# A change to a kernel

A Trainium2 kernel in raw Bass. Each change is traced through the code before it is run; then its result is given, and at the end why.

## The inputs

From the reference program:

~~~python
D_MODEL = 2048
BATCH = 1
SEQ = 256
DEPTH = 1
CHUNK = 64
D_PLE = 256
FOX_HEAD_DIM = 64
FOX_WIDTH = D_MODEL // 2
FOX_HEADS = FOX_WIDTH // FOX_HEAD_DIM
Q_BLOCK = 128
SSD_HEAD_DIM = 64
SSD_WIDTH = D_MODEL // 2
SSD_HEADS = SSD_WIDTH // SSD_HEAD_DIM
SSD_GROUPS = 2
SSD_STATE = 128
SSD_CONV = 4
SSD_CONV_DIM = SSD_WIDTH + 2 * SSD_GROUPS * SSD_STATE
MIX_WIDTH = FOX_WIDTH + SSD_WIDTH
IN_SPLITS = [
    FOX_WIDTH,
    FOX_WIDTH,
    FOX_WIDTH,
    FOX_HEADS,
    SSD_WIDTH,
    SSD_GROUPS * SSD_STATE,
    SSD_GROUPS * SSD_STATE,
    SSD_WIDTH,
    SSD_HEADS,
]
IN_COLS = int(sum(IN_SPLITS))
D_FF = 5632
FFN_CONV = 3
EPS = 1e-6
kernel_name = "hybrid_fox_ssd_convffn_ple"
_drawn_inputs = setup_inputs
def setup_inputs(seed: int = 0) -> dict:
    key = jax.random.key(seed)
    ks = jax.random.split(key, 24)
    f32 = jnp.float32
    def nrm(k, shape, scale):
        return jax.random.normal(k, shape, f32) * scale
    def gain(k, shape):
        return 1.0 + 0.05 * jax.random.normal(k, shape, f32)
    dt0 = jnp.exp(jax.random.uniform(ks[8], (DEPTH, SSD_HEADS), f32,
                                     np.log(1e-3).astype(np.float32), np.log(1e-1).astype(np.float32)))
    dt_bias = dt0 + jnp.log(-jnp.expm1(-dt0))
    return {
        "x": jax.random.normal(ks[0], (BATCH, SEQ, D_MODEL), f32),
        "p": jax.random.normal(ks[1], (DEPTH, BATCH, SEQ, D_PLE), f32),
        "mix_norm_w": gain(ks[2], (DEPTH, D_MODEL)),
        "w_in": nrm(ks[3], (DEPTH, D_MODEL, IN_COLS), D_MODEL ** -0.5),
        "fox_forget_bias": jax.random.uniform(ks[4], (DEPTH, FOX_HEADS), f32, 1.0, 4.0),
        "ssd_conv_w": nrm(ks[5], (DEPTH, SSD_CONV, SSD_CONV_DIM), SSD_CONV ** -0.5),
        "ssd_conv_b": nrm(ks[6], (DEPTH, SSD_CONV_DIM), 0.02),
        "ssd_dt_bias": dt_bias,
        "ssd_A_log": jnp.log(jax.random.uniform(ks[7], (DEPTH, SSD_HEADS), f32, 1.0, 16.0)),
        "ssd_D": gain(ks[9], (DEPTH, SSD_HEADS)),
        "ssd_norm_w": gain(ks[10], (DEPTH, SSD_WIDTH)),
        "w_out": nrm(ks[11], (DEPTH, MIX_WIDTH, D_MODEL), MIX_WIDTH ** -0.5),
        "ffn_norm_w": gain(ks[12], (DEPTH, D_MODEL)),
        "w_gate_up": nrm(ks[13], (DEPTH, D_MODEL, 2 * D_FF), D_MODEL ** -0.5),
        "ffn_conv_w": nrm(ks[14], (DEPTH, FFN_CONV, D_FF), FFN_CONV ** -0.5),
        "ffn_conv_b": nrm(ks[15], (DEPTH, D_FF), 0.02),
        "w_down": nrm(ks[16], (DEPTH, D_FF, D_MODEL), D_FF ** -0.5),
        "ple_norm_w": gain(ks[17], (DEPTH, D_MODEL)),
        "w_ple_gate": nrm(ks[18], (DEPTH, D_MODEL, D_MODEL), D_MODEL ** -0.5),
        "w_ple_proj": nrm(ks[19], (DEPTH, D_PLE, D_MODEL), D_PLE ** -0.5),
        "final_norm_w": gain(ks[20], (D_MODEL,)),
    }
def setup_inputs(seed=0):
    import zlib
    import numpy as np
    out = dict(_drawn_inputs(seed))
    spreads = {}
    factors = {'ssd_conv_b': 3.428, 'ffn_conv_b': 6.964, 'ple_norm_w': 8.0}
    for name, (base, spread) in spreads.items():
        noise = np.random.default_rng([zlib.crc32(name.encode()), seed]).standard_normal(out[name].shape)
        drawn = base * np.exp(spread * noise) if base else spread * noise
        out[name] = __import__('jax').numpy.asarray(drawn.astype(out[name].dtype))
    for name, factor in factors.items():
        out[name] = (out[name] * factor).astype(out[name].dtype)
    return out
~~~

## The kernel

This version passes the check below. Parts that the changes do not touch are left out, as marked.

~~~python
from contextlib import ExitStack
import concourse.bass as bass
from concourse import mybir
F32 = mybir.dt.float32
F32R = mybir.dt.float32r
BF16 = mybir.dt.bfloat16
ALU = mybir.AluOpType
ACT = mybir.ActivationFunctionType
AX_X = mybir.AxisListType.X
P = 128
EPS = 1e-6
MASKED = -1e30
# ... lines 13 to 15 left out
MT = COLS // P
# ... lines 17 to 20 left out
def build(nc, x, p, mix_norm_w, w_in, fox_forget_bias, ssd_conv_w, ssd_conv_b, ssd_dt_bias, ssd_A_log,
          ssd_D, ssd_norm_w, w_out, ffn_norm_w, w_gate_up, ffn_conv_w, ffn_conv_b, w_down, ple_norm_w,
          w_ple_gate, w_ple_proj, final_norm_w, out):
    _, T, D = x.shape
    TT = T // P
    KD = D // P
    DP = p.shape[3]
    H = fox_forget_bias.shape[1]
# ... lines 29 to 32 left out
    GN = (CW - W) // 2
    G = GN // P
# ... lines 35 to 37 left out
    KC = ssd_conv_w.shape[1]
# ... lines 39 to 69 left out
    OUT_SETS, DOWN_SETS = (SET_B, SET_A, SET_C, SET_D), (SET_C, SET_A, SET_B, SET_D)
# ... lines 71 to 93 left out
    with ctx:
        def sb(name, shape, dt=F32):
            return ctx.enter_context(nc.sbuf_tensor(name, shape, dt))
        def sem(name):
            return ctx.enter_context(nc.semaphore(name))
# ... lines 99 to 103 left out
        ident = sb("ident", [P, P])
# ... lines 105 to 117 left out
        top = [0]
        def at(name, shape, dt=F32, offset=None):
            size = 4 if dt != BF16 else 2
            for n in shape[1:]:
                size *= n
            offset = top[0] if offset is None else offset
            top[0] = max(top[0], (offset + size + 31) // 32 * 32)
# ... lines 125 to 130 stand in the diff
        probT_hi, probT_lo = (at(f"probT_{n}", [P, 2, 3 * P], F32R, offset=(24 + 3 * i) * K1) for i, n in enumerate(("hi", "lo")))
        y_part = at("y_part", [HD, 2, T], offset=30 * K1)
        v_parts = at("v_parts", [P, TT, H, 2 * HD], F32R, offset=40 * K1)
        xdt = at("xdt", [P, TT, W], offset=32 * K1)
        xdt_parts = at("xdt_parts", [P, TT, H, 2 * HD], F32R, offset=40 * K1)
        zT = at("zT", [P, WT, T], offset=32 * K1)
        y_foxT = at("y_foxT", [P, WT, T], offset=56 * K1)
        xsT = at("xsT", [P, WT, T], offset=64 * K1)
        bcT = at("bcT", [P, 2 * G, T], offset=72 * K1)
        cbT = at("cbT", [P, G, 3 * P], offset=76 * K1)
        conv_in = at("conv_in", [P, 2, T + 4])
        conv_out = at("conv_out", [P, 2, 2, T])
        prob = at("prob", [P, 2, 3 * P])
        mT = at("mT", [P, 2, 3 * P])
# ... lines 145 to 156 stand in the diff
        neg_max = at("neg_max", [P, H, TT])
        row_sum = at("row_sum", [P, H, TT])
        row_inv = at("row_inv", [P, H, TT])
        y_sum = at("y_sum", [P, T])
        y_rms = y_sum
        x_squares = at("x_squares", [P, D], offset=0)
        ptok = at("ptok", [P, TT, DP], offset=56 * K1)
# ... lines 164 to 170 stand in the diff
        idle_in = at("idle_in", [P, COLS], BF16, offset=72 * K1)
        mixHi, mixLo = at("mixHi", [P, KD, T], F32R, 0), at("mixLo", [P, KD, T], F32R, 16 * K1)
        act_parts = at("act_parts", [P, FT, 2, T], F32R, 0)
        actHi, actLo = act_parts[:, :, 0, :], act_parts[:, :, 1, :]
        top[0] = 8 * FT * T
        gate_in = at("gate_in", [P, 2, 2, T + 4])
        gate_out = at("gate_out", [P, 2, T])
        silu_g = at("silu_g", [P, 2, T])
        up = at("up", [P, 2, T])
        gate_x = at("gate_x", [P, TT, COLS], offset=16 * K1)
        pg_sig = at("pg_sig", [P, TT, COLS], offset=20 * K1)
        gain_fin = at("gain_fin", [P, D], offset=24 * K1)
        squares = at("squares", [P, COLS], offset=32 * K1)
        out_ssq = at("out_ssq", [P, TT, NDN], offset=34 * K1)
        last_hi, last_lo = (at(n, [P, KP - 1, CHUNK], F32R, offset=36 * K1 + 4 * CHUNK * (KP - 1) * i)
                            for i, n in enumerate(("last_hi", "last_lo")))
        out_sum, out_root, out_rms = (at(n, [P, TT], offset=34 * K1 + 128 * (i + 1))
                                      for i, n in enumerate(("out_sum", "out_root", "out_rms")))
        unread = at("unread", [P, 1], offset=34 * K1 + 512)
        ps = ctx.enter_context(nc.psum_tensor("ps", [P, 8, 512], F32))
# ... lines 191 to 199 left out
        w_landed = [sem(f"w_landed{s}") for s in range(RING)]
        w_hi_made, w_lo_made, w_used = sem("w_hi_made"), sem("w_lo_made"), sem("w_used")
        gain_landed, gain_turned, gain_copied = sem("gain_landed"), sem("gain_turned"), sem("gain_copied")
        par_landed, p_landed = sem("par_landed"), sem("p_landed")
        tables_loaded, idle_in_made = sem("tables_loaded"), sem("idle_in_made")
        x_landed = [sem(f"x_landed{j}") for j in range(len(X_PIECES))]
        fd_landed, small_landed, alog_landed = sem("fd_landed"), sem("small_landed"), sem("alog_landed")
        pool_step, consts_made, masks_made = sem("pool_step"), sem("consts_made"), sem("masks_made")
        par_turned, par_copied, p_turned, p_hi_made, p_lo_made = map(
            sem, ("par_turned", "par_copied", "p_turned", "p_hi_made", "p_lo_made"))
        x_turned, x_new = sem("x_turned"), sem("x_new")
        h_hi_made, h_lo_made = sem("h_hi_made"), sem("h_lo_made")
        x_squared, x_summed, root_made, rms_col_made, rms_spread, rms_made = map(
            sem, ("x_squared", "x_summed", "root_made", "rms_col_made", "rms_spread", "rms_made"))
        rms_placed = sem("rms_placed")
        dve_evac = sem("dve_evac")
        part_made, part_added, part_used, conv_first = map(sem, ("part_made", "part_added", "part_used", "conv_first"))
        conv_step, silu_made = sem("conv_step"), sem("silu_made")
        xs_turned, xdt_made, xdt_hi_made, xdt_lo_made = map(sem, ("xs_turned", "xdt_made", "xdt_hi_made", "xdt_lo_made"))
        cb_ready, cb_copied = sem("cb_ready"), sem("cb_copied")
        wfd_hi_made, wfd_lo_made, fd_ready, fd_step, fd_abs, fd_exp, a_exp = map(
            sem, ("wfd_hi_made", "wfd_lo_made", "fd_ready", "fd_step", "fd_abs", "fd_exp", "a_exp"))
# ... lines 222 to 233 stand in the diff
        ffn_part, ffn_step, ffn_silu, ffn_act, ffn_hi, ffn_lo = map(
            sem, ("ffn_part", "ffn_step", "ffn_silu", "ffn_act", "ffn_hi", "ffn_lo"))
        ffn_out, ffn_gain, gain_fin_landed, stored = map(sem, ("ffn_out", "ffn_gain", "gain_fin_landed", "stored"))
        gate_first, ple_sig, ple_mul, out_added, out_squared, out_gained = map(
            sem, ("gate_first", "ple_sig", "ple_mul", "out_added", "out_squared", "out_gained"))
        out_sum_made, out_root_made, out_rms_made = map(sem, ("out_sum_made", "out_root_made", "out_rms_made"))
        out_final, out_final_act = sem("out_final"), sem("out_final_act")
        block = ctx.enter_context(nc.Block())
        def load_chunk(sp, n, src, q=0):
            if n >= RING:
                sp.wait_ge(w_lo_made, n + RING * q - RING + 1)
            sp.dma_start(w_raw[:, n % RING, :].rearrange("p (a c) -> p a c", a=src.shape[1]), src).then_inc(w_landed[n % RING], 16)
        def load_unit_chunk(sp, n, src, q=0):
            if n >= RING:
                sp.wait_ge(w_lo_made, n + RING * q - RING + 1)
            for a in range(2):
                sp.dma_start(w_raw[:, n % RING, a * COLS:(a + 1) * COLS].rearrange("p (b c) -> p b c", b=2),
                             src[:, a, :, :]).then_inc(w_landed[n % RING], 16)
# ... lines 252 to 266 left out
        def make_lo(dve, n, q=0):
            dve.wait_ge(w_hi_made, n + RING * q + 1)
            hi, lo = parts(n)
            dve.tensor_tensor(lo, w_raw[:, n % RING, :], hi, ALU.subtract).then_inc(w_lo_made, 1)
# ... lines 271 to 273 left out
        def multiply(pe, n, opHi, opLo, tiles, bank_of, q=0, between=None):
            pe.wait_ge(w_lo_made, n + RING * q + 1)
            s = n % RING
            for i, (k, m, start, stop) in enumerate(tiles):
                if between and i == len(tiles) // 2:
                    between()
                dst = ps[:, bank_of[m // 2], (m % 2) * T:(m % 2) * T + T]
# ... lines 281 to 285 left out
        def multiply_wide(pe, n, both_of, bank_of, first, last, q=0):
            pe.wait_ge(w_lo_made, n + RING * q + 1)
            tiles = CHUNK // P
            for i in range(tiles):
                k, m = divmod(i, len(bank_of))
                both = both_of(k)
# ... lines 292 to 300 left out
        def turned_x(norm, k):
            if norm == 0:
                bank, turn = X_BANKS[(k // 2) % len(X_BANKS)], k // 2
            else:
                bank = (OUT_SETS, DOWN_SETS)[norm - 1][k // MT][k % MT // 2]
                turn = KD // 2 + NDN * (norm - 1) + k // MT
            return ps[:, bank, k % 2 * T:(k % 2 + 1) * T], turn + 1
        def multiply_group(pe, n, g, c, only=(0, 1), between=None):
# ... lines 309 to 317 left out
            for i, (kk, t) in enumerate(order):
# ... lines 319 to 321 left out
                dst = ps[:, g.banks[t], :]
# ... lines 323 to 435 left out
        S_BANKS = (0, 1, 7)
        TURN_BANK, SPARE_BANK = 6, 7
        X_BANKS = (0, 1, 6, 7)
        XS_BANKS = (0, 1, 6, 7)
        groups = {g.name: g for g in in_groups + out_groups}
        s_bank = lambda h: S_BANKS[h % 3]
        @block.sync
        def _(sp):
# ... lines 444 to 453 left out
            sp.dma_start(bias_tok[:, 0:H], fox_forget_bias[0:1, :].to_broadcast([P, H])).then_inc(small_landed, 16)
            sp.dma_start(bias_tok[:, H:2 * H], ssd_dt_bias[0:1, :].to_broadcast([P, H])).then_inc(small_landed, 16)
            sp.dma_start(a_tok[:, H:2 * H], ssd_A_log[0:1, :].to_broadcast([P, H])).then_inc(alog_landed, 16)
            sp.dma_start(d_all[:, :], ssd_D[0:1, :].to_broadcast([P, H])).then_inc(small_landed, 16)
            load_chunk(sp, RING + 1, chunk_of(*front[RING + 1]))
            def param_rows(dst_tile, at_row, src, n):
                sp.dma_start(par_rows[at_row:at_row + n, dst_tile, :], as_rows(src)).then_inc(par_landed, 16)
            row = 0
# ... lines 462 to 490 left out
            for i, (g, c) in enumerate(tail):
                load_chunk(sp, n_ple + i, chunk_of(g, c))
                if i == RING:
                    sp.dma_start(gain_fin[:, :], final_norm_w.rearrange("(a n) -> a n", a=1).to_broadcast([P, D])).then_inc(gain_fin_landed, 16)
# ... lines 495 to 503 left out
        def _(pool):
            steps = [0]
            def link(ins):
                steps[0] += 1
                ins.then_inc(pool_step, 1)
            def linked():
                pool.wait_ge(pool_step, steps[0])
            def select(dst, src, keep, fill, base, per_partition, per_column, n):
                return pool.affine_select(out=dst, in_=src, compare_op=keep, fill=fill, base=base,
                                          pattern=[[per_column, n]], channel_multiplier=per_partition)
            pool.memset(a_tok[:, 0:H], 1.0).then_inc(consts_made, 1)
            link(pool.memset(ident[:, :], 0.0))
# ... lines 516 to 522 stand in the diff
            pool.memset(ones[:, :], 1.0).then_inc(consts_made, 1)
            link(select(sel_f[:, :], sel_f[:, :], ALU.not_equal, 1.0, 0, 1, -1, 2 * H))
            linked()
# ... lines 526 to 539 stand in the diff
                if b > 0:
                    linked()
                link(pool.tensor_tensor(sq[:, :, :] if b > 0 else sumsq[:, :, :], pair, pair, ALU.mult))
                if b > 0:
                    linked()
                    link(pool.tensor_tensor(sumsq[:, :, :], sumsq[:, :, :], sq[:, :, :], ALU.add))
            linked()
            pool.tensor_tensor(sumsq[:, 0, :], sumsq[:, 0, :], sumsq[:, 1, :], ALU.add).then_inc(y_squared, 1)
        @block.tensor
        def _(pe):
# ... lines 550 to 556 left out
            pe.transpose(ps[:, 4, 0:KD], mix_rows[:, :], ident[0:KD, 0:KD]).then_inc(gain_turned, 1)
# ... lines 558 to 597 left out
            def spread_placed(norm, bank):
                pe.wait_ge(rms_placed, TT)
                pe.matmul(ps[:, bank, 0:T], ones[:, :], sumsq[:, 0, :], start=True, stop=True,
                          skip_group_check=True).then_inc(rms_spread, 1)
# ... lines 602 to 630 left out
            def turn_falls():
                pe.wait_ge(falls_made, 1)
                for t in range(TT):
                    mm = pe.transpose(ps[0:2 * H, SPARE_BANK, T + t * P:T + (t + 1) * P], fdt[:, 5, t, :], ident[:, :])
                mm.then_inc(falls_turned, 1)
            def cums():
                pe.wait_ge(cum_made, 1)
                for t in range(TT):
                    mm = pe.transpose(ps[:, SPARE_BANK, P + t * 2 * H:P + (t + 1) * 2 * H],
                                      cum[:, t * P:(t + 1) * P], ident[0:2 * H, 0:2 * H])
                mm.then_inc(cum_turned, 1)
            def cb(g):
                if g == 0:
                    pe.wait_ge(silu_made, 2)
                    pe.wait_ge(dt_copied, 2)
                else:
                    pe.wait_ge(cb_copied, g)
                for s, l0, width, dst in ((0, 0, T, 0), (1, P, P, T)):
# ... lines 649 to 659 stand in the diff
                if 2 <= i < H + 2:
                    h = i - 2
                    pe.wait_ge(prob_normed, 2 * h + 2)
                    if h >= 1:
                        pe.wait_ge(prob_lo_made, h)
                    for b in range(3):
                        mm = pe.transpose(ps[:, TURN_BANK, b * P:(b + 1) * P], prob[:, h % 2, b * P:(b + 1) * P], ident[:, :])
                    mm.then_inc(prob_turned, 1)
                if i >= 3:
# ... lines 669 to 674 left out
                    for n, (probs, width, t) in enumerate(VALUE_ORDER):
                        a, b, dst = ((0, T, 0), (T, 3 * P, P))[t]
                        mm = pe.matmul(ps[0:width, s_bank(h + 1), dst:T], v_parts[:, t, h, 0:width], probs[:, h % 2, a:b],
                                       start=n == 0, stop=n >= 2, skip_group_check=True)
                    mm.then_inc(o_ready, 1)
                if i < H:
                    h = i
                    bank = s_bank(h)
# ... lines 683 to 688 stand in the diff
                        pe.wait_ge(y_made, h - 3)
                    keys = (kE, kO)[h % 2]
                    pe.matmul(ps[:, bank, 0:P], qT[:, h // 2, 0:P], keys[:, h // 2, 0:P],
# ... lines 692 to 716 stand in the diff
                    pe.wait_ge(par_copied, 1)
                    pe.wait_ge(p_lo_made, 1)
                else:
                    pe.wait_ge(fd_copied, 1)
                    pe.wait_ge(cb_copied, G)
                for t in range(TT):
                    for j in range(WT // 2):
                        mm = pe.transpose(ps[:, XS_BANKS[TT * half + t], j * P:(j + 1) * P],
                                          xsT[:, WT // 2 * half + j, t * P:(t + 1) * P], ident[:, :])
                    mm.then_inc(xs_turned, 1)
            def gate_norm():
                pe.wait_ge(y_squared, 1)
                pe.wait_ge(y_made, H)
                pe.matmul(ps[:, SPARE_BANK, 0:T], ones[:, :], sumsq[:, 0, :], start=True, stop=True).then_inc(y_sums_made, 1)
            steps = dict(turn_par=turn_par, stats0=stats0, fd=fd, turn_fd=turn_fd, turn_falls=turn_falls, cums=cums, cb=cb, fox=fox,
                         ssd=ssd, turn_xs=turn_xs, gate_norm=gate_norm, turn_out=turn_out)
            for n, (g, c) in enumerate(front):
# ... lines 734 to 774 left out
            for g in range(NDN):
                n0 = n_down + g * KDN
                def chunk(j):
# ... lines 778 to 781 left out
                    for kk, t in order:
                        a, b = (o_[:, 2 * j + kk, t * P:(t + 1) * P] for o_ in (actHi, actLo))
                        hi, lo = (w[:, n % RING, kk * COLS:(kk + 1) * COLS] for w in (w_hi, w_lo))
                        dst = ps[:, DOWN_SETS[g][t], :]
# ... lines 786 to 819 left out
        def _(act):
# ... lines 821 to 833 left out
            def root_x(norm):
# ... lines 835 to 839 left out
                act.activation(root[:, T:T + TT], x_sum[:, norm, :], ACT.Sqrt, bias=eps[:, :], scale=1.0 / D).then_inc(root_made, 1)
            def conv_silu(u):
                act.wait_ge(conv_step, CONV_STEPS * (u + 1))
                dst = bcT[:, 2 * u:2 * u + 2, :] if u < 2 else xsT[:, 2 * (u - 2):2 * (u - 2) + 2, :]
                act.activation(dst, conv_out[:, u % 2, :, :], ACT.Silu).then_inc(silu_made, 1)
            def leave_v(g):
# ... lines 846 to 848 left out
                for t in range(TT):
                    act.activation(v_parts[:, t, heads, 0:HD], ps[:, g.banks[t], :].rearrange("p (h d) -> p h d", d=HD),
                                   ACT.Copy, scale=rms_col[:, t:t + 1]).then_inc(v_hi_made, 1)
# ... lines 852 to 861 left out
            def conv_first_tap(u):
# ... lines 863 to 865 left out
                for e in range(2):
                    ch = conv_channel(u) + e
                    act.activation(conv_out[:, u % 2, e, :], conv_in[:, e, 4:4 + T], ACT.Identity, bias=par_cb[:, ch:ch + 1],
                                   scale=par_cw[KC - 1][:, ch:ch + 1]).then_inc(conv_first, 1)
# ... lines 870 to 886 left out
            def fd():
# ... lines 888 to 890 left out
                act.activation(fdt[:, 2, :, :], fdt[:, 1, :, :], ACT.Exp, scale=-1.0).then_inc(fd_exp, 1)
                act.wait_ge(alog_landed, 16)
                act.activation(a_tok[:, H:2 * H], a_tok[:, H:2 * H], ACT.Exp).then_inc(a_exp, 1)
            def fox(i):
# ... lines 895 to 900 left out
                if i >= 3:
# ... lines 902 to 905 left out
                    copy(y_part[:, h % 2, :], ps[HD:2 * HD, s_bank(h + 1), 0:T]).then_inc(y_part_made, 1)
                if i < H:
# ... lines 908 to 911 left out
                    for t, (a, b) in enumerate(((0, P), (P, 3 * P))):
                        act.activation(prob[:, h % 2, a:b], ps[:, s_bank(h), a:b], ACT.Exp,
                                       bias=neg_max[:, h, t:t + 1], accum_out=row_sum[:, h, t:t + 1]).then_inc(prob_made, 1)
            def ssd(i):
                if 1 <= i < H + 1:
                    h = i - 1
                    act.wait_ge(m_made, h + 1)
                    if h >= 2:
                        act.wait_ge(yo_ready, h - 1)
                    copy(mT_hi[:, h % 2, :], mT[:, h % 2, :]).then_inc(m_hi_made, 1)
                if i >= 2:
                    h = i - 2
                    act.wait_ge(yo_ready, h + 1)
                    if h >= 2:
                        act.wait_ge(y_summed, h - 1)
# ... lines 927 to 939 stand in the diff
                copy(mixHi[:, 2 * b:2 * b + 2, :], y_foxT[:, 2 * b:2 * b + 2, :]).then_inc(mix_hi_made, 1)
            def gate_norm():
                act.wait_ge(y_sums_made, 1)
                act.activation(root[:, 0:T], ps[:, SPARE_BANK, 0:T], ACT.Sqrt, bias=eps[:, :], scale=1.0 / W).then_inc(y_root_made, 1)
            def split_ssd(b):
                act.wait_ge(y_normed, 2 * b + 2)
                copy(mixHi[:, WT + 2 * b:WT + 2 * b + 2, :], xsT[:, 2 * b:2 * b + 2, :]).then_inc(mix_hi_made, 1)
            def leave_out(i):
# ... lines 948 to 985 left out
            def ffn_unit_hi(u):
                act.wait_ge(ffn_act, u + 1)
                dst = actHi[:, 2 * u:2 * u + 2, :] if isinstance(u, int) else actHi[:, bass.ds(u * 2, 2), :]
                copy(dst, gate_out[:, :, :]).then_inc(ffn_hi, 1)
# ... lines 990 to 1028 left out
            def ple_sigmoid(i, only=(0, 1)):
                for t in only:
# ... lines 1031 to 1037 left out
                    act.activation(pg_sig[:, t, :], ps[:, GATE_BANKS[i % 2][t], :], ACT.Sigmoid,
                                   scale=rms_col[:, t:t + 1]).then_inc(ple_sig, 1)
# ... lines 1040 to 1059 left out
            for t in range(TT):
# ... lines 1061 to 1065 left out
                act.activation(out_root[:, t:t + 1], out_sum[:, t:t + 1], ACT.Sqrt, bias=eps[:, :], scale=1.0 / D).then_inc(out_root_made, 1)
# ... lines 1067 to 1074 left out
        def _(dve):
            def make_h(norm, k, gain):
                dve.wait_ge(h_hi_made, norm * KD + k // 2 * 2 + 2)
                dve.scalar_tensor_tensor(hLo[:, k, :], turned_x(norm, k)[0], gain[:, k:k + 1], hHi[:, k, :],
                                         ALU.mult, ALU.subtract).then_inc(h_lo_made, 1)
            def add_columns(i, banks):
                for t in range(TT):
                    cols = xtok[:, t, i * COLS:(i + 1) * COLS]
                    dve.tensor_tensor(cols, ps[:, banks[t], :], cols, ALU.add).then_inc(x_new, 1)
# ... lines 1084 to 1089 left out
            def place_rms(norm):
                dve.wait_ge(rms_col_made, norm + 1)
                for t in range(TT):
                    dve.tensor_scalar(sumsq[:, 0, t * P:(t + 1) * P], ident[:, :], rms_col[:, t:t + 1], None,
                                      ALU.mult).then_inc(rms_placed, 1)
# ... lines 1095 to 1101 left out
            def conv_taps(u, a, b):
                dve.wait_ge(conv_first, 2 * u + 2)
                for back in range(a, b):
                    for e in range(2):
                        dst, src = conv_out[:, u % 2, e, :], conv_in[:, e, 4 - back:4 - back + T]
# ... lines 1107 to 1109 left out
                        dve.scalar_tensor_tensor(dst, src, par_cw[KC - 1 - back][:, ch:ch + 1], dst,
                                                 ALU.mult, ALU.add).then_inc(conv_step, 1)
            def leave_q0():
                dve.wait_ge(w_used, done["q0"] + 1)
                for b in range(2):
                    ins = dve.scalar_tensor_tensor(qT[:, 2 * b:2 * b + 2, :], pair(groups["q0"].banks[b]), HD ** -0.5,
                                                   rms[:, :, :], ALU.mult, ALU.mult)
                ins.then_inc(dve_evac, 1)
            def take_part(g):
                i = wide_names.index(g.name)
                part, half = part_of(g), "ab".index(g.name[-1])
                dve.wait_ge(part_made, i + 1)
                dve.tensor_tensor(part[:, :, :], ps[:, g.banks[0]:g.banks[0] + 2, 0:T], part[:, :, :], ALU.add).then_inc(part_added, 1)
                dve.wait_ge(part_added, i + 1)
# ... lines 1124 to 1130 stand in the diff
                    dve.wait_ge(conv_step, CONV_STEPS * i + 1)
                    return
                k = MT * int(g.name[1]) + 2 * half
                if g.name[0] == "q":
                    ins = dve.scalar_tensor_tensor(qT[:, k:k + 2, :], part[:, :, :], HD ** -0.5, rms[:, :, :], ALU.mult, ALU.mult)
                elif g.name[0] == "k":
                    for keys, a in ((kE, 0), (kO, P // 2)):
                        r = slice(a, a + P // 2)
                        ins = dve.tensor_tensor(keys[r, k:k + 2, :], part[r, :, :], rms[r, :, :], ALU.mult)
                else:
                    ins = dve.tensor_tensor(zT[:, k:k + 2, :], part[:, :, :], rms[:, :, :], ALU.mult)
                ins.then_inc(z_scaled if g.name[0] == "z" else part_used, 1)
            def stats0():
                dve.wait_ge(p_hi_made, 1)
                dve.tensor_tensor(pLo[:, :, :], pair(0), pHi[:, :, :], ALU.subtract).then_inc(p_lo_made, 1)
                copy_rms(0, SPARE_BANK)
            fd_count = [0]
            by_tok = lambda i: fdt[:, i, :, :]
            def link(ins):
                fd_count[0] += 1
                ins.then_inc(fd_step, 1)
                dve.wait_ge(fd_step, fd_count[0])
# ... lines 1153 to 1164 left out
            def softplus():
                dve.wait_ge(fd_exp, 1)
                link(dve.tensor_scalar(by_tok(3), by_tok(2), 2.0, None, ALU.add))
                link(dve.reciprocal(by_tok(3), by_tok(3)))
                link(dve.tensor_tensor(by_tok(3), by_tok(2), by_tok(3), ALU.mult))
                link(dve.tensor_tensor(by_tok(4), by_tok(3), by_tok(3), ALU.mult))
                link(dve.tensor_scalar(by_tok(1), by_tok(4), 1.0 / 15, None, ALU.mult))
                for n in (13, 11, 9, 7, 5, 3):
                    link(dve.scalar_tensor_tensor(by_tok(1), by_tok(1), 1.0 / n, by_tok(4), ALU.add, ALU.mult))
                link(dve.scalar_tensor_tensor(by_tok(1), by_tok(1), 1.0, by_tok(3), ALU.add, ALU.mult))
                link(dve.tensor_scalar(by_tok(4), by_tok(0), 0.0, None, ALU.max))
                dve.scalar_tensor_tensor(dt_tok[:, :, :], by_tok(1), 2.0, by_tok(4), ALU.mult, ALU.add).then_inc(dt_copied, 1)
                dve.wait_ge(dt_copied, 1)
                dve.wait_ge(a_exp, 1)
                dve.wait_ge(consts_made, 4)
                dve.scalar_tensor_tensor(by_tok(5), dt_tok[:, :, :], -1.0, a_tok[:, :].unsqueeze(1).to_broadcast([P, TT, 2 * H]),
# ... lines 1181 to 1206 stand in the diff
                dve.tensor_scalar(ncum_tok[:, :, :], turned, -1.0, None, ALU.mult).then_inc(dt_copied, 1)
# ... lines 1208 to 1218 stand in the diff
                for t in range(TT):
                    dve.wait_ge(v_hi_made, TT * half + t + 1)
                    dve.scalar_tensor_tensor(v_parts[:, t, heads, HD:2 * HD], ps[:, g.banks[t], :].rearrange("p (h d) -> p h d", d=HD),
                                             rms_col[:, t:t + 1], v_parts[:, t, heads, 0:HD],
                                             ALU.mult, ALU.subtract).then_inc(v_lo_made, 1)
            def fox(i):
                if i < H:
                    h = i
                    dve.wait_ge(s_ready, h + 1)
                    for t, (a, b) in enumerate(((0, P), (P, 3 * P))):
                        dve.reduce_max(neg_max[:, h, t:t + 1], ps[:, s_bank(h), a:b], AX_X, negate=True).then_inc(max_made, 1)
                if 1 <= i < H + 1:
# ... lines 1231 to 1234 left out
                    for t, (a, b) in enumerate(((0, P), (P, 3 * P))):
                        dve.tensor_scalar(prob[:, h % 2, a:b], prob[:, h % 2, a:b], row_inv[:, h, t:t + 1], None,
                                          ALU.mult).then_inc(prob_normed, 1)
                if 2 <= i < H + 2:
                    h = i - 2
                    dve.wait_ge(prob_hi_made, h + 1)
                    dve.tensor_tensor(probT_lo[:, h % 2, :], ps[:, TURN_BANK, 0:3 * P], probT_hi[:, h % 2, :],
                                      ALU.subtract).then_inc(prob_lo_made, 1)
                if i >= 3:
# ... lines 1244 to 1246 left out
                    dve.tensor_tensor(y_foxT[at_:at_ + HD, h // 2, :], ps[0:HD, s_bank(h + 1), 0:T], y_part[:, h % 2, :],
                                      ALU.add).then_inc(y_made, 1)
            def ssd(i):
                if 1 <= i < H + 1:
                    h = i - 1
                    dve.wait_ge(m_hi_made, h + 1)
                    dve.tensor_tensor(mT_lo[:, h % 2, :], mT[:, h % 2, :], mT_hi[:, h % 2, :], ALU.subtract).then_inc(m_lo_made, 1)
                if i >= 2:
                    h = i - 2
                    rows_ = slice((h % 2) * HD, (h % 2 + 1) * HD)
                    dve.wait_ge(yo_part_made, h + 1)
                    if h >= 1:
                        dve.wait_ge(ys_made, h)
                    dve.tensor_tensor(y_sum[rows_, :], ps[0:HD, s_bank(h), 0:T], y_part[:, h % 2, :], ALU.add).then_inc(y_summed, 1)
                if i < H:
                    h = i
# ... lines 1263 to 1269 stand in the diff
                    dve.wait_ge(y_summed, h + 1)
                    head = xsT[rows_, h // 2, :]
                    dve.scalar_tensor_tensor(head, head, d_all[rows_, h:h + 1], y_sum[rows_, :], ALU.mult, ALU.add).then_inc(ys_made, 1)
            def turn_xs(half):
                heads = slice(half * H // 2, (half + 1) * H // 2)
                h0 = H + half * (H // 2)
                by_head = lambda t: t.rearrange("p (h d) -> p h d", d=HD)
                cols = slice(half * COLS, (half + 1) * COLS)
                for t in range(TT):
                    i = TT * half + t
                    dve.wait_ge(xs_turned, i + 1)
                    if i == 0:
                        dve.wait_ge(dt_copied, 1)
                    dve.tensor_tensor(by_head(xdt[:, t, cols]), by_head(ps[:, XS_BANKS[i], :]),
                                      dt_tok[:, t, h0:h0 + H // 2].unsqueeze(2).to_broadcast([P, H // 2, HD]),
                                      ALU.mult).then_inc(xdt_made, 1)
                for t in range(TT):
                    dve.wait_ge(xdt_hi_made, TT * half + t + 1)
                    dve.tensor_tensor(xdt_parts[:, t, heads, HD:2 * HD], by_head(xdt[:, t, cols]), xdt_parts[:, t, heads, 0:HD],
                                      ALU.subtract).then_inc(xdt_lo_made, 1)
            def split_fox(b):
                dve.wait_ge(mix_hi_made, b + 1)
                dve.tensor_tensor(mixLo[:, 2 * b:2 * b + 2, :], y_foxT[:, 2 * b:2 * b + 2, :], mixHi[:, 2 * b:2 * b + 2, :],
                                  ALU.subtract).then_inc(mix_lo_made, 1)
            def gate_mul(half):
                dve.wait_ge(ys_made, H)
                dve.wait_ge(z_made, 2 * half + 2)
                tiles = slice(MT * half, MT * (half + 1))
                dve.tensor_tensor(xsT[:, tiles, :], xsT[:, tiles, :], zT[:, tiles, :], ALU.mult).then_inc(gated, 1)
# ... lines 1299 to 1301 left out
            def scale_ssd(b):
                dve.wait_ge(y_rms_made, 1)
                for k in (2 * b, 2 * b + 1):
                    dve.scalar_tensor_tensor(xsT[:, k, :], xsT[:, k, :], par_ssdn[:, k:k + 1], y_rms[:, :],
                                             ALU.mult, ALU.mult).then_inc(y_normed, 1)
            def split_ssd(b):
                dve.wait_ge(mix_hi_made, WT // 2 + b + 1)
                dve.tensor_tensor(mixLo[:, WT + 2 * b:WT + 2 * b + 2, :], xsT[:, 2 * b:2 * b + 2, :],
                                  mixHi[:, WT + 2 * b:WT + 2 * b + 2, :], ALU.subtract).then_inc(mix_lo_made, 1)
# ... lines 1311 to 1337 left out
            for n in range(len(front)):
# ... lines 1339 to 1344 left out
                if n == NORM:
                    invert_root(0)
                    dve.wait_ge(wfd_hi_made, 1)
                    dve.tensor_tensor(w_fd_parts[:, :, 2 * H:4 * H], w_fd[:, :, :], w_fd_parts[:, :, 0:2 * H],
                                      ALU.subtract).then_inc(wfd_lo_made, 1)
                run(dve_after, n, steps)
            def ffn_unit_conv(u, half, b):
# ... lines 1352 to 1357 left out
                dve.tensor_tensor(buf[:, :, 4:4 + T], ps[:, banks[0]:banks[0] + 2, 0:T], sumsq[:, :, :],
                                  ALU.add).then_inc(ffn_step, 1)
                dve.wait_ge(ffn_step, base + 1)
                dve.tensor_tensor(buf[:, :, 4:4 + T], buf[:, :, 4:4 + T], rms[:, :, :], ALU.mult).then_inc(ffn_step, 1)
# ... lines 1362 to 1465 left out
            for t in range(TT):
# ... lines 1467 to 1474 left out
                for i in range(NDN // 2, NDN):
# ... lines 1476 to 1478 left out
                    else:
                        ins = dve.scalar_tensor_tensor(piece, piece, out_rms[:, t:t + 1], gain_fin[:, i * COLS:D],
# ... lines 1481 to 1499 left out
~~~

## The check

Each version is built for the chip and then run in the instruction-level simulator with its race detector on. The run must end, and the outputs must be finite and agree with the reference within bounds. A version can fail by a data race, a semaphore race, a deadlock, NaN or inf, wrong values, a read of memory that it has not written, or a refusal by the build. The simulator fills memory that was never written with NaN and refuses most reads of bytes that still belong to an earlier tile.

## Change 1, to the kernel above

~~~diff
--- before.py
+++ after.py
@@ -125,6 +125,7 @@
             assert arena + top[0] <= nc.sbuf_usable_end, (name, arena + top[0], nc.sbuf_usable_end)
             return nc.alloc_sbuf_tensor_at(name, shape, dt, offset=arena + offset)
         K1 = 1024
+        ROWS_AHEAD = 4
         qT = at("qT", [P, WT, T], offset=0)
         kE = at("kE", [P, WT, T], offset=8 * K1)
         kO = at("kO", [P, WT, T], offset=16 * K1)
@@ -145,12 +146,14 @@
         decay, mT_hi, mT_lo = prob, probT_hi, probT_lo
         w_fd = at("w_fd", [P, KD, 2 * H], offset=24 * K1)
         w_fd_parts = at("w_fd_parts", [P, KD, 4 * H], F32R, offset=26 * K1)
-        ssd_row, fox_row = at("ssd_row", [P, 3 * P], F32R), at("fox_row", [P, 3 * P], F32R)
+        ssd_rows, fox_row = at("ssd_rows", [2 * H, 3 * P]), at("fox_row", [P, 3 * P], F32R)
+        ssd_rows_dram = nc.dram_tensor("ssd_rows_dram", [H, 3 * P], F32)
+        ssd_spread = at("ssd_spread", [P, ROWS_AHEAD, 3 * P], offset=56 * K1)
         sel = at("sel", [P, 2 * H], F32R)
         sel_f = at("sel_f", [P, 2 * H])
         ident_r = at("ident_r", [P, P], F32R)
-        mask_q, mask_s = at("mask_q", [P, P], F32R), at("mask_s", [P, P], F32R)
-        mask_qf, mask_sf = (at(n, [P, P], offset=30 * K1 + 512 * i) for i, n in enumerate(("mask_qf", "mask_sf")))
+        mask_q = at("mask_q", [P, P], F32R)
+        mask_qf, causal = at("mask_qf", [P, P], offset=30 * K1), at("causal", [P, 3 * P], offset=30 * K1 + 512)
         dt_tok = at("dt_tok", [P, TT, 2 * H])
         ncum_tok = at("ncum_tok", [P, TT, 2 * H])
         d_all = at("d_all", [P, H])
@@ -164,7 +167,7 @@
         par_rows = at("par_rows", [P, 3, P], offset=58 * K1)
         mix_rows = at("mix_rows", [KD, P], offset=60 * K1)
         scan_keep, cum = at("scan_keep", [2 * H, T], offset=64 * K1), at("cum", [2 * H, T], offset=65 * K1)
-        row_src = at("row_src", [2 * H, 4, T], offset=66 * K1)
+        row_src = at("row_src", [2 * H, 2, T], offset=66 * K1)
         fd_raw = at("fd_raw", [4 * H, T], offset=66 * K1)
         fdt = at("fdt", [P, 6, TT, 2 * H], offset=70 * K1)
         bias_tok, a_tok = (at(n, [P, 2 * H], offset=70 * K1 + (12 + i) * 8 * H) for i, n in enumerate(("bias_tok", "a_tok")))
@@ -222,12 +225,14 @@
         fd_copied, fd_turned, falls_made, falls_turned, cum_made, cum_turned = map(
             sem, ("fd_copied", "fd_turned", "falls_made", "falls_turned", "cum_made", "cum_turned"))
         cum_ready, dt_copied, causal_rounded = sem("cum_ready"), sem("dt_copied"), sem("causal_rounded")
+        ssd_rows_made, ssd_rows_out = sem("ssd_rows_made"), sem("ssd_rows_out")
+        spread_landed = [sem(f"spread_landed{s}") for s in range(ROWS_AHEAD)]
         v_hi_made, v_lo_made = sem("v_hi_made"), sem("v_lo_made")
         s_ready, max_made, prob_made, inv_made, prob_normed, prob_turned, prob_hi_made, prob_lo_made = map(
             sem, ("s_ready", "max_made", "prob_made", "inv_made", "prob_normed", "prob_turned", "prob_hi_made", "prob_lo_made"))
         o_ready, y_part_made, y_made = map(sem, ("o_ready", "y_part_made", "y_made"))
-        e_ready, decay_made, m_made, m_hi_made, m_lo_made, yo_ready, yo_part_made, y_summed, ys_made = map(
-            sem, ("e_ready", "decay_made", "m_made", "m_hi_made", "m_lo_made", "yo_ready", "yo_part_made", "y_summed", "ys_made"))
+        decay_made, m_made, m_hi_made, m_lo_made, yo_ready, yo_part_made, y_summed, ys_made = map(
+            sem, ("decay_made", "m_made", "m_hi_made", "m_lo_made", "yo_ready", "yo_part_made", "y_summed", "ys_made"))
         z_scaled, z_made, gated, y_squared, y_sums_made, y_root_made, y_rms_made, y_normed = map(
             sem, ("z_scaled", "z_made", "gated", "y_squared", "y_sums_made", "y_root_made", "y_rms_made", "y_normed"))
         mix_hi_made, mix_lo_made = sem("mix_hi_made"), sem("mix_lo_made")
@@ -516,7 +521,7 @@
             link(pool.memset(sel_f[:, :], 0.0))
             link(pool.memset(scan_keep[:, :], 1.0))
             link(pool.memset(mask_qf[:, :], 0.0))
-            link(pool.memset(mask_sf[:, :], 0.0))
+            link(pool.memset(causal[:, :], 1.0))
             pool.memset(eps[:, :], EPS).then_inc(consts_made, 1)
             linked()
             select(ident[:, :], ident[:, :], ALU.not_equal, 1.0, 0, 1, -1, P).then_inc(consts_made, 1)
@@ -526,14 +531,23 @@
             select(sel_f[:, :], sel_f[:, :], ALU.not_equal, 1.0, -2 * H, 1, -1, 2 * H).then_inc(masks_made, 1)
             select(scan_keep[:, P:P + 1], scan_keep[:, P:P + 1], ALU.is_ge, 0.0, H - 1, -1, 0, 1).then_inc(masks_made, 1)
             select(mask_qf[:, :], mask_qf[:, :], ALU.is_ge, MASKED, 0, 1, -1, P).then_inc(masks_made, 1)
-            select(mask_sf[:, :], mask_sf[:, :], ALU.is_ge, MASKED, 0, -1, 1, P).then_inc(masks_made, 1)
-            pool.wait_ge(masks_made, 4)
+            for a in (0, T):
+                select(causal[:, a:a + P], causal[:, a:a + P], ALU.is_ge, 0.0, 0, -1, 1, P).then_inc(masks_made, 1)
+            pool.wait_ge(masks_made, 5)
             for i, half in enumerate((kE[P // 2:P, :, :], kO[0:P // 2, :, :], conv_in[:, :, 0:4])):
                 pool.memset(half, 0.0).then_inc(masks_made, 1)
-                pool.wait_ge(masks_made, 5 + i)
+                pool.wait_ge(masks_made, 6 + i)
             with nc.allow_non_contiguous_dma(reason="the forget and dt columns of w_in are 16 wide"):
                 pool.dma_start(w_fd[:, :, 0:H], win_v[:, :, c_f:c_f + H]).then_inc(fd_landed, 16)
                 pool.dma_start(w_fd[:, :, H:2 * H], win_v[:, :, c_dt:c_dt + H]).then_inc(fd_landed, 16)
+            pool.wait_ge(ssd_rows_made, 3)
+            pool.dma_start(ssd_rows_dram[:, :], ssd_rows[H:2 * H, :]).then_inc(ssd_rows_out, 16)
+            pool.wait_ge(ssd_rows_out, 16)
+            for h in range(H):
+                if h >= ROWS_AHEAD:
+                    pool.wait_ge(decay_made, 2 * (h - ROWS_AHEAD) + 2)
+                pool.dma_start(ssd_spread[:, h % ROWS_AHEAD, :], ssd_rows_dram[h:h + 1, :].to_broadcast([P, 3 * P])
+                               ).then_inc(spread_landed[h % ROWS_AHEAD], 16)
             for b in range(WT // 2):
                 pool.wait_ge(gated, b // 2 + 1)
                 pair = xsT[:, 2 * b:2 * b + 2, :]
@@ -649,11 +663,11 @@
                     mm = pe.matmul(ps[:, SPARE_BANK, dst:dst + width], bcT[:, g, s * P:(s + 1) * P],
                                    bcT[:, G + g, l0:l0 + width], start=True, stop=True, skip_group_check=True)
                 mm.then_inc(cb_ready, 1)
-            def exponent_terms(bank, j, row, mask, start):
-                pe.matmul(ps[:, bank, 0:3 * P], sel[:, j:j + 1].to_broadcast([P, P]), row[:, :],
-                          start=start, stop=False, skip_group_check=True)
+            def exponent_terms(bank, j):
+                pe.matmul(ps[:, bank, 0:3 * P], sel[:, j:j + 1].to_broadcast([P, P]), fox_row[:, :],
+                          start=False, stop=False, skip_group_check=True)
                 both = ps[:, bank, :].rearrange("p (a b) -> p a b", b=T)[:, :, 0:P]
-                return pe.matmul(both, ident_r[:, :], mask[:, :].unsqueeze(1).to_broadcast([P, 2, P]),
+                return pe.matmul(both, ident_r[:, :], mask_q[:, :].unsqueeze(1).to_broadcast([P, 2, P]),
                                  start=False, stop=True, skip_group_check=True)
             VALUE_ORDER = ((probT_hi, 2 * HD, 0), (probT_hi, 2 * HD, 1), (probT_lo, HD, 1), (probT_lo, HD, 0))
             def fox(i):
@@ -683,6 +697,8 @@
                     if h == 0:
                         pe.wait_ge(*part_freed["k1b"])
                         pe.wait_ge(y_summed, H)
+                        pe.wait_ge(cum_ready, 1)
+                        pe.wait_ge(causal_rounded, 2)
                     if h == 3:
                         pe.wait_ge(prob_made, 2)
                     if h >= 4:
@@ -692,25 +708,20 @@
                               start=True, stop=False, skip_group_check=True)
                     pe.matmul(ps[:, bank, P:3 * P], qT[:, h // 2, P:T], keys[:, h // 2, :],
                               start=False, stop=False, skip_group_check=True)
-                    exponent_terms(bank, h, fox_row, mask_q, start=False).then_inc(s_ready, 1)
+                    exponent_terms(bank, h).then_inc(s_ready, 1)
             def ssd(i):
                 if i >= 2:
                     h = i - 2
+                    if h == 0:
+                        pe.wait_ge(xdt_lo_made, 2 * TT)
+                    if h >= 3:
+                        pe.wait_ge(y_summed, h - 2)
                     pe.wait_ge(m_lo_made, h + 1)
                     for n, (m, width, t) in enumerate(VALUE_ORDER):
                         a, b, dst = ((0, T, 0), (T, 3 * P, P))[t]
                         mm = pe.matmul(ps[0:width, s_bank(h), dst:T], xdt_parts[:, t, h, 0:width], m[:, h % 2, a:b],
                                        start=n == 0, stop=n >= 2, skip_group_check=True)
                     mm.then_inc(yo_ready, 1)
-                if i < H:
-                    h = i
-                    if h == 0:
-                        pe.wait_ge(cum_ready, 2)
-                        pe.wait_ge(causal_rounded, 3)
-                        pe.wait_ge(xdt_lo_made, 2 * TT)
-                    if h >= 3:
-                        pe.wait_ge(y_summed, h - 2)
-                    exponent_terms(s_bank(h), H + h, ssd_row, mask_s, start=True).then_inc(e_ready, 1)
             def turn_xs(half):
                 pe.wait_ge(silu_made, 4 + 2 * half)
                 if half == 0:
@@ -927,13 +938,13 @@
                     copy(y_part[:, h % 2, :], ps[HD:2 * HD, s_bank(h), 0:T]).then_inc(yo_part_made, 1)
                 if i < H:
                     h = i
-                    act.wait_ge(e_ready, h + 1)
+                    act.wait_ge(spread_landed[h % ROWS_AHEAD], 16 * (h // ROWS_AHEAD + 1))
                     if h >= 2:
                         act.wait_ge(m_made, h - 1)
                     if h == 0:
                         act.wait_ge(dt_copied, 2)
                     for t, (a, b) in enumerate(((0, T), (T, 3 * P))):
-                        act.activation(decay[:, h % 2, a:b], ps[:, s_bank(h), a:b], ACT.Exp,
+                        act.activation(decay[:, h % 2, a:b], ssd_spread[:, h % ROWS_AHEAD, a:b], ACT.Exp,
                                        bias=ncum_tok[:, t, H + h:H + h + 1]).then_inc(decay_made, 1)
             def split_fox(b):
                 act.wait_ge(y_made, H)
@@ -1124,7 +1135,7 @@
                 if g.name[0] in "bx":
                     if i == 0:
                         dve.wait_ge(par_copied, 1)
-                        dve.wait_ge(masks_made, 7)
+                        dve.wait_ge(masks_made, 8)
                     else:
                         dve.wait_ge(conv_step, CONV_STEPS * i)
                     dve.tensor_tensor(conv_in[:, :, 4:4 + T], part[:, :, :], rms[:, :, :], ALU.mult).then_inc(conv_step, 1)
@@ -1181,26 +1192,24 @@
                                          ALU.mult, ALU.mult).then_inc(falls_made, 1)
             def cumulate():
                 dve.wait_ge(falls_turned, 1)
-                dve.wait_ge(masks_made, 7)
+                dve.wait_ge(masks_made, 8)
                 dve.tensor_tensor_scan(cum[:, :], scan_keep[:, :], ps[0:2 * H, SPARE_BANK, T:2 * T], 0.0,
                                        ALU.mult, ALU.add).then_inc(cum_made, 1)
                 dve.wait_ge(cum_made, 1)
             def make_row(attention):
                 n, c = 2 * H, cum[:, :]
-                src = row_src[:, 2 * attention:2 * attention + 2, :].rearrange("h a t -> h (a t)")[:, 0:3 * P]
-                if attention:
-                    dst = fox_row
-                    link(dve.tensor_scalar(src[:, 0:P], c[:, 0:P], -1.0, None, ALU.mult))
-                    link(dve.tensor_scalar(src[:, P:3 * P], c, -1.0, None, ALU.mult))
-                else:
-                    dst = ssd_row
-                    link(dve.tensor_copy(src[:, 0:P], c[:, 0:P]))
-                    link(dve.tensor_scalar(src[:, P:T], c[:, P:T], c[:, P - 1:P], None, ALU.add))
-                    link(dve.tensor_copy(src[:, T:3 * P], c[:, P:T]))
-                    dve.tensor_copy(sel[:, :], sel_f[:, :])
-                link(dve.tensor_copy(dst[2 * n:P, :], kE[2 * n:P, 0:2, :].rearrange("p a t -> p (a t)")[:, 0:3 * P]))
-                link(dve.tensor_copy(dst[0:n, :], src))
-                dve.tensor_tensor(dst[n:2 * n, :], src, dst[0:n, :], ALU.subtract).then_inc(cum_ready, 1)
+                if not attention:
+                    dve.tensor_copy(ssd_rows[:, 0:P], c[:, 0:P]).then_inc(ssd_rows_made, 1)
+                    dve.tensor_scalar(ssd_rows[:, P:T], c[:, P:T], c[:, P - 1:P], None, ALU.add).then_inc(ssd_rows_made, 1)
+                    dve.tensor_copy(ssd_rows[:, T:3 * P], c[:, P:T]).then_inc(ssd_rows_made, 1)
+                    return
+                src = row_src[:, :, :].rearrange("h a t -> h (a t)")[:, 0:3 * P]
+                link(dve.tensor_scalar(src[:, 0:P], c[:, 0:P], -1.0, None, ALU.mult))
+                link(dve.tensor_scalar(src[:, P:3 * P], c, -1.0, None, ALU.mult))
+                dve.tensor_copy(sel[:, :], sel_f[:, :])
+                link(dve.tensor_copy(fox_row[2 * n:P, :], kE[2 * n:P, 0:2, :].rearrange("p a t -> p (a t)")[:, 0:3 * P]))
+                link(dve.tensor_copy(fox_row[0:n, :], src))
+                dve.tensor_tensor(fox_row[n:2 * n, :], src, fox_row[0:n, :], ALU.subtract).then_inc(cum_ready, 1)
             def cums():
                 dve.wait_ge(cum_turned, 1)
                 turned = ps[:, SPARE_BANK, P:P + TT * 2 * H].rearrange("p (t h) -> p t h", t=TT)
@@ -1208,11 +1217,12 @@
             def round_causal():
                 dve.wait_ge(masks_made, 4)
                 dve.wait_ge(consts_made, 4)
-                for rounded, values in ((ident_r, ident), (mask_q, mask_qf), (mask_s, mask_sf)):
+                for rounded, values in ((ident_r, ident), (mask_q, mask_qf)):
                     dve.tensor_copy(rounded[:, :], values[:, :]).then_inc(causal_rounded, 1)
             def cb(g):
                 dve.wait_ge(cb_ready, g + 1)
-                dve.tensor_copy(cbT[:, g, :], ps[:, SPARE_BANK, 0:3 * P]).then_inc(cb_copied, 1)
+                dve.wait_ge(masks_made, 5)
+                dve.tensor_tensor(cbT[:, g, :], ps[:, SPARE_BANK, 0:3 * P], causal[:, :], ALU.mult).then_inc(cb_copied, 1)
             def leave_v(g):
                 half = int(g.name[1])
                 heads = slice(half * H // 2, (half + 1) * H // 2)
@@ -1263,7 +1273,8 @@
                     dve.wait_ge(decay_made, 2 * h + 2)
                     if h >= 2:
                         dve.wait_ge(m_lo_made, h - 1)
-                    dve.tensor_tensor(mT[:, h % 2, :], decay[:, h % 2, :], cbT[:, h * G // H, :], ALU.mult).then_inc(m_made, 1)
+                    dve.scalar_tensor_tensor(mT[:, h % 2, :], decay[:, h % 2, :], 1.0, cbT[:, h * G // H, :],
+                                             ALU.min, ALU.mult).then_inc(m_made, 1)
                 if i >= 2:
                     h = i - 2
                     rows_ = slice((h % 2) * HD, (h % 2 + 1) * HD)
~~~

### Trace

1. The hunks in order.
- Arena: `ROWS_AHEAD = 4`. `ssd_row` and `mask_s` go. `ssd_rows` [32, 384], DRAM `ssd_rows_dram` [16, 384] and `ssd_spread` [P, 4, 384] at 56 K come in. `mask_sf` becomes `causal` [P, 384] at 30.5 K. `row_src` halves.
- Semaphores: `ssd_rows_made`, `ssd_rows_out` and four `spread_landed` are new; `e_ready` goes.
- Pool: `causal` is memset to 1 and gets two selects, `masks_made` ends at 8, and a DRAM bounce with 16 broadcast DMAs is added.
- PE: `exponent_terms` serves only fox, fox takes the row waits, and ssd loses its exponent matmuls.
- ACT: decay reads `ssd_spread`.
- DVE: `make_row`, `round_causal`, `cb`, two waits and the `mT` product change.

2. Space. `ssd_rows` is 1536 B and replaces `ssd_row` at 1536 B; `mask_s` frees 512 B. The fixed-offset tiles end well below `cbT` at 79 K, so the top falls and space closes.

3. Does `causal` overlap live data? It covers 30.5 K to 32 K. `w_fd_parts` is 16*64*4 = 4096 B from 26 K and ends at 30 K; `zT` and `xdt` start at 32 K. Only `y_part` (30 to 32 K) shares these bytes in this phase. ACT writes it after `yo_ready`. That follows `m_lo_made` and so DVE's product with `cbT`, and, through `xdt_lo_made` 4 and the wait `cb_copied, G` of `turn_xs(1)`, both `cb` calls. `mixLo` is later still. Closed.

4. Does `ssd_spread` overlap live data? It takes 4*1536 = 6144 B, 56 to 62 K. `v_parts` and `xdt_parts` end at 40 + 16 = 56 K. `ptok` (56 to 58 K), `par_rows` (58 to 59.5 K) and `mix_rows` (60 K) are early operands of PE transposes. The first spread DMA follows `ssd_rows_made` 3, hence `cum_made`, hence `falls_turned` on PE. `mix_rows` is transposed near the top of PE's program. `stats0` on DVE consumes the turned `p`. The Trainium skill states that MATMULs complete in program order, so transposes issued earlier are finished. The exact place of `turn_par` is in a left-out schedule, as is the definition of `part_of`.
The later owner is `y_foxT`. PE fox h = 0 waits `y_summed, H`, which needs all 16 decays read, so its writes come after every spread read. Closed on the printed lines.

5. `masks_made` by hand: `sel_f` 1, `scan_keep` 2, `mask_qf` 3, `causal[0:128]` 4, `causal[256:384]` 5, then `kE`, `kO`, `conv_in` 6, 7, 8. Pool waits 5, then 6, 7, 8. DVE's two waits become 8. `round_causal` still waits 4: may it pass before `mask_qf` is made? Each Q7 core is strict FIFO and an instruction completes when all eight are done, so value 4 implies the third select. `cb` waits 5 and needs both causal selects. The memset of `causal` is linked and followed by `linked()` before the selects. Closed.

6. Mask values: keep where -p + col >= 0, so column >= key. `cb` puts tile 0 against queries 0..255 at 0:256, and tile 1 against queries 128..255 at 256:384. The triangles are 0:128 and 256:384, exactly `for a in (0, T)`; 128:256 stays 1.

7. `make_row(0)`: three writes to disjoint columns 0:128, 128:256 and 256:384, each raising `ssd_rows_made`. Pool waits 3. The source `cum` is covered by the wait on `cum_made` in `cumulate`. Rows 16..31 go to DRAM, matching the former selector index `H + h`. Pool waits 16 before reading DRAM back, which is the ordering the skill requires between dependent DMAs. `cum` lies at 65 K under `xsT`; `conv_silu(2)` overwrites it after later DVE conv steps, and VectorE is FIFO. The call order is left out, but the old function read `cum` as well.

8. `make_row(1)`: `row_src` now starts at 66 K, formerly 68 K. The earlier user there is `fd_raw`, read by PE to build the values from which `cum` comes, so it is dead. `sel` is copied without a wait, then linked instructions follow, and the last subtract raises `cum_ready` to 1. PE fox h = 0 waits `cum_ready` 1 and `causal_rounded` 2, the two totals now produced. The zeros from `kE[64:128]` are covered by `masks_made` 8. Closed.

9. Pool spread loop: h = 0..3 go at once to slots 0..3. h = 4 waits `decay_made` 2 and overwrites slot 0 after both halves of head 0. h = 9 waits 12, after head 5, slot 1. h = 15 waits 24, after head 11. ACT waits 16*(h//4 + 1): head 4 needs 32, head 15 needs 64 on slot 3. A slot's second DMA is issued only after ACT consumed the first, so one semaphore never counts two in flight. No cycle: of the decays, ACT at head h needs only those of earlier heads. DVE, the source of the rows, waits on none of this first.

10. PE ssd after the removal. Head 0 waits `xdt_lo_made` 4, so banks 0, 1, 6, 7 of the `turn_xs` transposes are read. Bank 7's `cb` data was copied before `turn_xs(1)` by `cb_copied, G`. Head 3 takes bank 0 again and waits `y_summed` 1; DVE's sum had itself waited `yo_part_made` 1, so both readers are done. Head 15 (bank 0, last user head 12) waits 13. `start=n == 0` still opens the group with a write over all 256 columns. ACT no longer reads these banks for decay. Closed.

11. ACT decay slots: head 2 waits `m_made` 1 before rewriting slot 0. `bias` is `ncum_tok`, covered by `dt_copied` 2 at h = 0; later heads follow in order. DVE's product waits `decay_made` 2h+2, and the wait `cb_copied, G` of `turn_xs(1)` on PE reaches DVE through `xs_turned`.

12. New operands. `scalar_tensor_tensor` with immediate 1.0 has two SBUF inputs starting at partition 0, so no quadrant mismatch. `cb` has one PSUM and one SBUF input. DMA touches only SBUF and DRAM. All legal.

13. Does the unmasked exponent overflow? Above the diagonal the exponent is cum[l] - cum[s] > 0 over up to 127 steps. A head with initial dt near 0.1 and A near 12 falls by about 0.15*12 = 1.8 per step, about 230 in total; exp exceeds fp32 and yields inf. About two of the sixteen heads may do this. The consumer is `ALU.min` with 1.0 first, giving 1.0, then times the 0 in `cbT`: the result is 0, not NaN. On and below the diagonal the exponent is at most rounding above 0, so min changes nothing material. Nothing else reads `decay`. The output is finite and right; what remains is whether a transient inf in `decay` is itself rejected. The stated bound is on outputs, yet some risk is left.

14. Weighing. Counts, slots, banks and bytes close. The riskiest new access is the spread DMA over 56 to 62 K, closed by `ssd_rows_made` before it and `y_summed, H` after it. The leading possible fault is E, from the overflowing exponential, which `ALU.min` clamps before any product. The forecast is that the version passes.

Verdict before the run: it passes the check (chance of passing: 71 in 100).

### Result

The version produced NaN or inf.

~~~text
NonfiniteError: dt.float32@ssd_spread_71_set:[[1536, 128], [1, 256]]_acted has 1499 nonfinite elements, 4.5745849609375%
~~~

## Trying a fix

Step 13 names the fault: its overflowing Exp is the message's `_acted` result over `ssd_spread`, columns `[1, 256]`, with 1499 nonfinite elements. `ALU.min` comes after that checked result. The clamp must precede Exp, on both column pieces, as this patch does on DVE.

~~~diff
--- before.py
+++ after.py
@@ -227,4 +227,5 @@
         cum_ready, dt_copied, causal_rounded = sem("cum_ready"), sem("dt_copied"), sem("causal_rounded")
         ssd_rows_made, ssd_rows_out = sem("ssd_rows_made"), sem("ssd_rows_out")
+        exponent_made = sem("exponent_made")
         spread_landed = [sem(f"spread_landed{s}") for s in range(ROWS_AHEAD)]
         v_hi_made, v_lo_made = sem("v_hi_made"), sem("v_lo_made")
@@ -939,5 +940,5 @@
                 if i < H:
                     h = i
-                    act.wait_ge(spread_landed[h % ROWS_AHEAD], 16 * (h // ROWS_AHEAD + 1))
+                    act.wait_ge(exponent_made, 2 * h + 2)
                     if h >= 2:
                         act.wait_ge(m_made, h - 1)
@@ -945,6 +946,5 @@
                         act.wait_ge(dt_copied, 2)
                     for t, (a, b) in enumerate(((0, T), (T, 3 * P))):
-                        act.activation(decay[:, h % 2, a:b], ssd_spread[:, h % ROWS_AHEAD, a:b], ACT.Exp,
-                                       bias=ncum_tok[:, t, H + h:H + h + 1]).then_inc(decay_made, 1)
+                        act.activation(decay[:, h % 2, a:b], ssd_spread[:, h % ROWS_AHEAD, a:b], ACT.Exp).then_inc(decay_made, 1)
             def split_fox(b):
                 act.wait_ge(y_made, H)
@@ -1271,4 +1271,11 @@
                 if i < H:
                     h = i
+                    if h == 0:
+                        dve.wait_ge(dt_copied, 2)
+                    dve.wait_ge(spread_landed[h % ROWS_AHEAD], 16 * (h // ROWS_AHEAD + 1))
+                    for t, (a, b) in enumerate(((0, T), (T, 3 * P))):
+                        piece = ssd_spread[:, h % ROWS_AHEAD, a:b]
+                        dve.tensor_scalar(piece, piece, ncum_tok[:, t, H + h:H + h + 1], 0.0, ALU.add,
+                                          op1=ALU.min).then_inc(exponent_made, 1)
                     dve.wait_ge(decay_made, 2 * h + 2)
                     if h >= 2:
~~~

Exp now receives at most 0, so it cannot overflow; retained exponents keep their value. DVE clamps head h before waiting for its decay, and ACT waits for 2h + 2 clamps, so no cycle forms. Pool reloads the slot after `decay_made`, hence after both. No bytes are added, one semaphore is. The risks are the keyword form of the second operation and a fault after the first decay. Chance of passing: 85 in 100.

The patched version passed the check.

The pass confirms that bounding both pieces before `ACT.Exp` removes the nonfinite results; the patched version was not run on a chip. This cures the fault and keeps the DRAM rows and the spread. It adds an ordering: the decay of head h now also waits for DVE's `mT_lo` subtraction of head h-1, its `y_sum` addition of head h-2 and the clamp. It followed the `mT` product of head h-1 before as well, through the `mT_hi` copy that stands ahead of it in ACT's program. The `ALU.min` of the product is now redundant.

## Why change 1 failed

The deciding rule is the check's own: it lists "NaN or inf" as a failure, and it applies this to an activation's result. Before the change `mask_s`, built with `MASKED`, lowered the exponent in PSUM before `ACT.Exp`. On a chip (not run) min(inf, 1.0) times 0 should be 0, so likely only the checker objects.

The trace in hindsight. Step 13 went wrong at its end. It found the place and the arithmetic, then left open whether the inf in `decay` is rejected and said "The stated bound is on outputs". The check lists "NaN or inf" apart from its demand for finite outputs, and by the message it applies this to the activation's result (`_acted`), so the version fails before the min runs. Step 14 repeated the error by calling the fault merely possible, although step 13 estimated that about two of sixteen heads may overflow, and by forecasting a pass because `ALU.min` comes before any product.

The printed code sufficed: A is drawn up to 16, initial dt up to 0.1, and each masked block spans 127 steps. The changed `ACT.Exp` line carries no bound, while the removed `mask_s` term was the protection.

The patched version leaves the `masks_made` counts, the four spread slots, the PSUM banks and the byte ranges of steps 3 to 5, 9 and 10 as they were, and it passes, so these hold for this run; the wait on `spread_landed` it moved from ACT to DVE.

To carry over. When a mask moves from before an exponential to after it, bound the exponent at the masked positions from the input ranges. If it exceeds about 88.7 in fp32 on the checked inputs, this check fails at the exponential, whatever clamp or zero follows.
